# A change to a kernel

A Trainium2 kernel in raw Bass. Each change is traced through the code before it is run; then its result is given, and at the end why.

## The inputs

From the reference program:

~~~python
D_MODEL = 1024
BATCH = 1
SEQ = 256
DEPTH = 2
CHUNK = 64
N_MIXERS = 2
HEAD_SIZE = 64
N_HEADS = D_MODEL // HEAD_SIZE
D_FF = 4 * D_MODEL
CONV_WIDTH = 3
D_DECAY_LORA = 64
D_AAA_LORA = 64
D_MV_LORA = 32
D_GATE_LORA = 160
N_CONV_LAYERS = (DEPTH + 1) // 2
N_RWKV_LAYERS = DEPTH // 2
N_VRES = max(N_RWKV_LAYERS - 1, 0)
N_MOD = 6
NORM_EPS = 1e-6
GN_EPS = 64e-5
Q_BLOCK = 128
HEAD_DIM = 64
A_HEADS = D_MODEL // HEAD_DIM
A_KV_HEADS = 4
IDX_HEADS = 8
IDX_DIM = 64
TOPK_MAX = 256
B_HEADS = D_MODEL // HEAD_DIM
D_FF_2 = 4 * D_MODEL
ROPE_THETA = 10000.0
EPS = 1e-6
N_A = DEPTH // 2
N_B = DEPTH - N_A
A_Q = A_HEADS * HEAD_DIM
A_KV = A_KV_HEADS * HEAD_DIM
A_QI = IDX_HEADS * IDX_DIM
A_IN = A_Q + 2 * A_KV + A_QI + IDX_DIM + IDX_HEADS
A_SPLITS = [A_Q, A_Q + A_KV, A_Q + 2 * A_KV, A_Q + 2 * A_KV + A_QI, A_Q + 2 * A_KV + A_QI + IDX_DIM]
B_QK = B_HEADS * HEAD_DIM
B_KV_IN = 2 * B_QK + B_HEADS
_drawn_inputs = setup_inputs
def setup_inputs(seed=0):
    out = dict(first_inputs(seed))
    for name, value in second_inputs(seed + 1).items():
        if name != "x":
            out[name + "_2"] = value
    return out
def setup_inputs(seed=0):
    import zlib
    import numpy as np
    out = dict(_drawn_inputs(seed))
    spreads = {}
    factors = {'rw_w1': 6.603,
     'rw_w2': 5.769,
     'rw_a0': 2.797,
     'rw_a1': 3.127,
     'rw_a2': 2.884,
     'rw_ln_w': 2.964,
     'rw_ln_b': 4.306,
     'g_kv_2': 29.45,
     'g_attn_b_2': 28.976,
     'g_mlp_2': 4.816,
     'g_final_2': 30.468}
    for name, (base, spread) in spreads.items():
        noise = np.random.default_rng([zlib.crc32(name.encode()), seed]).standard_normal(out[name].shape)
        drawn = base * np.exp(spread * noise) if base else spread * noise
        out[name] = __import__('jax').numpy.asarray(drawn.astype(out[name].dtype))
    for name, factor in factors.items():
        out[name] = (out[name] * factor).astype(out[name].dtype)
    return out
~~~

## The kernel

This version passes the check below. Parts that the changes do not touch are left out, as marked.

~~~python
import itertools
from contextlib import ExitStack
import concourse.bass as bass
import numpy as np
from concourse import mybir
ALU = mybir.AluOpType
ACT = mybir.ActivationFunctionType
F32 = mybir.dt.float32
F32R = mybir.dt.float32r
AX_X = mybir.AxisListType.X
P = 128
SEQ = 256
# ... lines 13 to 19 left out
PAIRS = HEADS // 2
SLOTS = PAIRS // 2
CHUNK = 64
CHUNKS = SEQ // CHUNK
# ... lines 24 to 52 left out
def constant_table():
# ... lines 54 to 81 left out
    tok = np.arange(QT)[None, :, None] * P + i[:, None, None]
# ... lines 83 to 86 left out
def build(nc, A, out):
    with ExitStack() as ctx:
# ... lines 89 to 137 left out
        def c_(name):
            lo, hi = CONST_COLS[name]
            i = max(i for i in range(3) if CONST_AT[i] <= lo)
            return const[i][:, lo - CONST_AT[i]:hi - CONST_AT[i]]
        ident, mean_w, ones_w, head_ones, head_mean, rot_w = (c_(n) for n in ("ident", "mean", "ones", "head_ones", "head_mean", "rot"))
        level_t = c_("level_t").rearrange("p (j q) -> p j q", j=6)
# ... lines 144 to 189 left out
        PACKED = [P, 2, CHUNKS, CHUNK]
        DOUBLE = [P, 2, CHUNKS, 2 * CHUNK]
# ... lines 192 to 202 left out
        v_tok, inv_t, bk_tok = [], [], []
# ... lines 204 to 207 left out
        nb_t, nk_t = ([pair_new(f"{n}{i}", DOUBLE) for i in range(2)] for n in ("nb_t", "nk_t"))
# ... lines 209 to 213 left out
        n_m = [scratch_new(f"n_m{i}", PACKED) for i in range(2)]
# ... lines 215 to 218 left out
        t1 = at("t1", PACKED, rstd_off)
# ... lines 220 to 250 left out
        acc_all = ctx.enter_context(nc.psum_tensor("acc", [P, 2, 2, 2, SEQ], F32))
        acc = [acc_all[:, i % 2, i // 2, :, :] for i in range(4)]
        un_pair = ctx.enter_context(nc.psum_tensor("un", [P, 2, 2, SEQ], F32))
        side_pair = ctx.enter_context(nc.psum_tensor("side", [P, 2, 2, SEQ], F32))
        un = [un_pair[:, i, :, :] for i in range(2)]
# ... lines 256 to 270 left out
        def flat(b):
            return b[:, :, :].rearrange("p a s -> p (a s)")
        def bank4(b):
            return b[:, :, :].rearrange("p a s -> p (a s)").rearrange("p (c q) -> p c q", c=CHUNKS)
# ... lines 275 to 306 left out
        U_RWV = add_dense(A["rw_w_rkv"][0, 2], D)
# ... lines 308 to 332 left out
        BESIDE_SLOT = (U_RWV + 2, U_RWV + 3)
# ... lines 334 to 341 left out
        SLOT_SET = (2, 0, 1, 0)
# ... lines 343 to 374 left out
        hi_made, lo_made, unit_done, un_free = (sem(n) for n in ("hi_made", "lo_made", "unit_done", "un_free"))
# ... lines 376 to 445 left out
        for n, step in enumerate(wkv_prepare):
# ... lines 447 to 452 left out
        def late(m, j):
            return joined(m, j)[:, :, 1, :]
        def wkv_steps(slot):
            for step, j, q in WKV_STEPS:
                chain_step = step in ("rhs", "u", "sy")
                if 0 <= slot - chain_step < SLOTS:
                    yield step, slot - chain_step, j, q
# ... lines 460 to 467 left out
        def pair_banks(b, p):
            if b == 0 and p == 1:
                return acc[2], acc[3]
            return (acc[0], acc[1]) if p < (PAIRS_BESIDE if b else A_BESIDE) else (un[0], un[1])
        four_banks = (acc[3], acc[2], acc[3], un[0])
        def two_pairs(b, at_=0):
            return flat(b)[:, at_:at_ + P].rearrange("p (q s) -> p q s", q=2)
        def half_bank(b, at_):
            return flat(b)[:, 2 * P * at_:2 * P * (at_ + 1)].rearrange("p (c q) -> p c q", c=CHUNKS)
# ... lines 477 to 483 left out
        def _(sp):
            def load_unit(u):
                if u >= NSTAGE:
                    sp.wait_ge(lo_made, 2 * (u - NSTAGE + 1))
                if u == BESIDE_SLOT[0] + NSTAGE:
                    sp.wait_ge(sem("y_done"), CHUNKS)
                if u == BESIDE_SLOT[1] + NSTAGE:
# ... lines 491 to 560 left out
        g_done, v_done, gk_done, tok_done, tok_out, inv_ready, lak_ready, chain_input = (
            sem(n) for n in ("g_done", "v_done", "gk_done", "tok_done", "tok_out", "inv_ready", "lak_ready", "chain_input"))
# ... lines 563 to 578 left out
        def _(pool):
# ... lines 580 to 582 left out
            def link(ins):
                count[0] += 1
                ins.then_inc(chain, 1)
                pool.wait_ge(chain, count[0])
# ... lines 587 to 607 left out
            def build_ar(s):
                if s == 2:
                    pool.wait_ge(lo_made, 2 * (BESIDE_SLOT[1] + 1))
# ... lines 611 to 615 left out
                G.tensor_tensor(m[:, :, 1:CHUNK], nkk[:, :, 1:CHUNK], wc[:, :, 0:CHUNK - 1], ALU.mult)
                link(G.tensor_tensor(m[:, :, CHUNK:2 * CHUNK], in_chunks(rw_r[:, t, :]), wc, ALU.mult))
# ... lines 618 to 634 left out
                G.tensor_tensor(rw_v[:, t, :], rw_v[:, t, :], g_wkv[:, t, :], ALU.mult).then_inc(bonus_gated, 1)
            def group_add(j):
                pool.wait_ge(scaled, j + 1)
                pool.wait_ge(bonus_gated, j + 1)
                t = slice(*GN_GROUPS[j])
                G.tensor_tensor(rw_k[:, t, :], rw_k[:, t, :], rw_v[:, t, :], ALU.add).then_inc(group_done, 1)
            pool.wait_ge(const_mid_in, 16)
            for s in range(SLOTS):
# ... lines 643 to 656 stand in the diff
                if s >= 2:
                    group_gate(s - 2)
                    group_add(s - 2)
                gate_products(s)
            group_weigh(2)
            group_gate(2)
            group_gate(3)
            group_add(2)
# ... lines 665 to 667 left out
            for r in range(N_ROPE):
# ... lines 669 to 674 left out
                if r in (ROPE_K, ROPE_Q, ROPE_Q + 1):
                    u = U_QA + 1 + r - ROPE_K
                    pool.wait_ge(rope_done, r + 1)
                    pool.wait_ge(lo_made, 2 * u)
                    for s in range(2):
# ... lines 680 to 682 left out
                        ins.then_inc(lo_made, 1)
# ... lines 684 to 692 left out
        def _(act):
            A_ = nc.scalar.activation
            def split_half(u, s):
# ... lines 696 to 703 left out
                if u == U_F:
                    A_(four_of(w_hi[u % 2], half), four_times(stage[u % NSTAGE], half), ACT.Copy).then_inc(hi_made, 1)
                    return
                A_(w_hi[u % 2][:, half, 0:n], stage[u % NSTAGE][:, half, 0:n], ACT.Copy).then_inc(hi_made, 1)
# ... lines 708 to 712 left out
            def link(ins):
                count[0] += 1
                ins.then_inc(chain, 1)
                act.wait_ge(chain, count[0])
# ... lines 717 to 735 left out
            def scale_high(n, a):
                if n in TURNED:
                    act.wait_ge(rms_ready, QT * n + a + 1)
                    A_(x_piece(xs_of(n), a, 1), x_piece(x, a, 1), ACT.Copy, scale=rms[:, a:a + 1]).then_inc(xs_high_made, 1)
# ... lines 740 to 777 left out
            def tiles_high(n, tiles, dst, gain_):
                for t in tiles:
# ... lines 780 to 782 left out
                    elif dst is z_hi:
                        act.wait_ge(h_lo_made, H_BASE[n] + h_lows(n, t if t < 4 else t + 2))
                    A_(dst[:, t, :], raw_tile(t), ACT.Copy, scale=gain_[:, t:t + 1]).then_inc(h_hi_made, 1)
# ... lines 786 to 813 left out
            def norm_split(n, gain_, shift, later=None, between=None):
                base = H_BASE[n]
                for t in range(KT):
# ... lines 817 to 824 left out
                    A_(h_hi[:, t, :], tmp[:, t, :], ACT.Copy).then_inc(h_hi_made, 1)
                if later is not None:
                    split(later)
            def row_copy(r, low, high):
                act.wait_ge(row_done, r + 1)
                A_(gate_rows[r][:, 0:HALF], flat(low), ACT.Copy)
                A_(gate_rows[r][:, HALF:D], flat(high), ACT.Copy).then_inc(row_out, 1)
            def z_split(zc, j):
                act.wait_ge(zf_ready, zf_count(zc))
                A_(z_hi[:, 2 * j:2 * j + 2, :], zf[zc % 2][:], ACT.Copy).then_inc(z_hi_made, 1)
            def evac(u, v, dst, scale=1.0):
                act.wait_ge(unit_done, u + 1)
                A_(dst, un[v % 2][:], ACT.Copy, scale=scale).then_inc(un_free, 1)
            def mlp(m, n_next, gain_next=None):
                u, v, zc = U_MLP[m], V_MLP[m], Z_MLP[m]
                for g in range(GROUPS):
                    for j in range(UPD):
                        uu = u + 2 * UPD * g + j
                        if m == 0:
                            act.wait_ge(unit_done, uu + 1)
                            A_(relu_b[j % 2][:], un[(v + j) % 2][:], ACT.Relu).then_inc(relu_ready, 1)
                        else:
                            act.wait_ge(unit_done, uu + 1)
                            A_(up_sum[j % 2][:], up_pair[j % 2][:, :, 1, :], ACT.Copy).then_inc(low_copied, 1)
# ... lines 849 to 859 left out
                        if g == 0 and m >= 2:
# ... lines 861 to 864 left out
                            elif j == 2:
# ... lines 866 to 871 left out
                    elif n_next in DEFERRED:
# ... lines 873 to 875 left out
            def copy_set(i):
# ... lines 877 to 885 left out
                A_(ada_row[i % 2][:], ada_sums(i)[:, i % 2, :], ACT.Copy).then_inc(ada_copied, 1)
# ... lines 887 to 894 left out
            for j in range(12):
# ... lines 896 to 902 left out
                if j == 9:
                    row_copy(0, acc[0], acc[1])
# ... lines 905 to 908 left out
            def mix_split(m):
                act.wait_ge(mix_ready, m + 1)
                A_(mix_dst[m // KT][:, m % KT, :], mixf[:, m % 4, :], ACT.Copy).then_inc(mix_hi, 1)
# ... lines 912 to 918 left out
            def wkv_build(s):
                if s:
                    act.wait_ge(built, s)
                t = slice(2 * s, 2 * s + 2)
                A_(w_cum[:], rw_c[:, t, :], ACT.Exp, scale=-DECAY).then_inc(exp_ready, 1)
                A_(w_inv[:], rw_c[:, t, :], ACT.Exp, scale=DECAY).then_inc(exp_ready, 1)
            def lora1_outs():
                act.wait_ge(lora1_done, 1)
                A_(lora_tok[:, :, 0:RD], side_row[:, :, 0:RD], ACT.Tanh).then_inc(lora1_out, 1)
                A_(lora_tok[:, :, RD:P], side_row[:, :, RD:P], ACT.Copy).then_inc(lora1_out, 1)
# ... lines 929 to 931 left out
            def lora1_turned_out():
                act.wait_ge(lora1_turned, 1)
                A_(lora_h[:, 0:2, :], stat_ps[:, :, :], ACT.Copy).then_inc(lora1_out, 1)
                A_(lora_h[:, 2, :], misc[:, 0, :], ACT.Copy).then_inc(lora1_out, 1)
            def lora2_outs(half):
                for n in range(4):
# ... lines 938 to 940 left out
                    A_(rw_a[:, t, :], acc[n // 2][:, n % 2, :], ACT.Sigmoid, bias=vecT[:, VEC_A0 + t:VEC_A0 + t + 1]).then_inc(lora2_out, 1)
                    A_(rw_c[:, t, :], acc[2 + n // 2][:, n % 2, :], ACT.Sigmoid, bias=vecT[:, VEC_W0 + t:VEC_W0 + t + 1]).then_inc(lora2_out, 1)
# ... lines 943 to 953 left out
            for j in range(8):
# ... lines 955 to 973 left out
                if j == 7:
# ... lines 975 to 977 left out
                    wkv_build(0)
                    inverse_norms(1)
            evac(U_RWV, V_RKV + 8, rw_v[:, 0:2, :])
            for k in range(4):
                act.wait_ge(lora2_done, 4 + k + 1)
                A_(g_wkv[:, 2 * k:2 * k + 2, :], acc[k][:], ACT.Copy).then_inc(lora2_out, 1)
            split(U_RWV + 2)
            evac(U_RWV + 1, V_RKV + 9, rw_v[:, 2:4, :])
            chunk_ends = rw_c[:].rearrange("p (t two) (c s) -> p two t c s", two=2, c=CHUNKS)[:, :, :, :, CHUNK - 1]
# ... lines 987 to 990 left out
            def cross_operands(s, half):
                if half == 0:
                    act.wait_ge(built, s + 1)
                    if s == 0:
                        act.wait_ge(lo_made, 2 * (BESIDE_SLOT[1] + 1))
                    if s >= 2:
                        act.wait_ge(y_done, CHUNKS * (s - 1))
                A_(ar_crossed[s][HEAD[1 - half]], ar[SLOT_AR[s]][HEAD[half], 1, :, :], ACT.Copy).then_inc(chain_input, 1)
            def value_evac(j, bank):
                act.wait_ge(unit_done, U_RWV + j + 1)
                act.wait_ge(sem("rw_ready"), 2)
                A_(rw_v[:, 2 * j:2 * j + 2, :], bank[:], ACT.Copy).then_inc(un_free, 1)
            def beside_steps(slot, n):
# ... lines 1004 to 1014 left out
                if slot < SLOTS and n in CROSSED_AT[min(slot, 1)]:
                    cross_operands(slot, CROSSED_AT[min(slot, 1)].index(n))
            def rw_split(j):
# ... lines 1018 to 1021 left out
                act.wait_ge(y_done, CHUNKS * (SLOTS - 1 if j < 2 else SLOTS))
                A_(z_hi[:, 2 * j:2 * j + 2, :], rw_k[:, 2 * j:2 * j + 2, :], ACT.Copy).then_inc(z_hi_made, 1)
            def group_step(step, j):
                t = slice(*GN_GROUPS[j])
                if step == "high":
                    rw_split(j)
                elif step == "square":
                    act.wait_ge(y_out, CHUNKS * (j + 1))
                    A_(rw_kk[:, t, :], y_wkv[:, t, :], ACT.Square).then_inc(ycsq_ready, 1)
                elif step == "ln":
                    act.wait_ge(gn_var_done, j + 1)
                    link(A_(rw_kk[:, t, :], gn_bank[:, :, :], ACT.Ln, bias=eps_group))
                elif step == "exp":
                    link(A_(rw_kk[:, t, :], rw_kk[:, t, :], ACT.Exp, scale=-0.5))
                elif step == "square_root":
                    A_(rw_r[:, t, :], rw_kk[:, t, :], ACT.Square).then_inc(gv_root, 1)
                else:
                    act.wait_ge(bonus_ready, j + 1)
                    for t in (2 * j, 2 * j + 1):
                        ins = A_(rw_v[:, t, :], rw_v[:, t, :], ACT.Identity, bias=vecT[:, VEC_LNB + t:VEC_LNB + t + 1])
                    ins.then_inc(bonus_shifted, 1)
# ... lines 1043 to 1054 stand in the diff
                            A_(late(x_crossed[to, q, :, :].rearrange("p c s -> p (c s)"), j),
                               late(inv_t[SLOT_SET[s]][rows, q, 2:4, :].rearrange("p c s -> p (c s)"), j), ACT.Copy)
                        act.wait_ge(t1_done, 10 * s + 2 * (j - 1) + q + 1)
                        A_(t1[:, q, :, :].rearrange("p (k c) s -> p k (c s)", k=2), level_banks(q, 0), ACT.Copy).then_inc(t1_out, 1)
                    elif step == "t1":
                        act.wait_ge(t1_done, 10 * s + 2 * (j - 1) + q + 1)
                        A_(t1[:, q, :, :], half_bank(acc[q], 0), ACT.Copy).then_inc(t1_out, 1)
# ... lines 1062 to 1067 stand in the diff
                    elif step == "u":
                        if 0 < j < CHUNKS - 1:
                            act.wait_ge(state_ready, (CHUNKS - 1) * s + j)
                            for m in range(2):
                                ins = A_(state_kept[:, m, :], state[(j - 1) % 2][:, m, :], ACT.Copy, scale=w_end[:, 2 * s + m, j:j + 1])
                            ins.then_inc(kept_ready, 1)
                        act.wait_ge(u_done, CHUNKS * s + j + 1)
                        A_(wkv_u[:], two_pairs(stat_ps, P), ACT.Copy).then_inc(u_out, 1)
# ... lines 1076 to 1101 left out
            def pair_scale(b, p):
                act.wait_ge(sum_ready, b + p + 1)
                for o in range(2):
                    m = pair_probs[p % 2][:, o, QUERY[0]]
                    ins = A_(m, m, ACT.Copy, scale=pair_stat[p % 2][:, 2, 0, o:o + 1])
                ins.then_inc(p0_ready, 1)
            def pair_turned_out(b, p):
# ... lines 1109 to 1111 left out
                for o in range(2):
                    ins = A_(pair_turned[:, o, :, :], flat((stat_ps, misc)[o])[:, 0:3 * P].rearrange("p (c q) -> p c q", c=3), ACT.Copy)
                ins.then_inc(pt_out, 1)
            def four_high(b, j):
                act.wait_ge(pv_done, b + 2 * j + 2)
                A_(z_hi[:, 2 * j:2 * j + 2, :], four_banks[j][:], ACT.Copy).then_inc(z_hi_made, 1)
            def rope_load(u, v, r, n, scale=1.0):
# ... lines 1119 to 1121 left out
                A_(rope_in[r % 2][:, 0:n, :], un[v % 2][:, 0:n, :], ACT.Copy, scale=scale).then_inc(un_free, 1)
            rope_load(U_KI, V_A, ROPE_KI, 1)
            split(U_KI + 2)
            for j in range(2):
                rope_load(U_QI + j, V_A + 1 + j, ROPE_QI + j, 2)
                if j == 1:
                    act.wait_ge(rope_done, ROPE_KI + 1)
                    A_(ki_fm[HD:P, 0, :], ki_fm[0:HD, 0, :], ACT.Copy).then_inc(ki_copied, 1)
                split(U_QI + j + 2)
            rope_load(U_KA, V_A + 3, ROPE_K, 2)
            def score_relus(qt):
                act.wait_ge(score_done, qt + 1)
                for n in range(IDX_HEADS // 2):
# ... lines 1135 to 1137 left out
                    A_(score_r[n % 2][:, :, 0:KEYS[qt]], acc[n][:, :, 0:KEYS[qt]], ACT.Relu).then_inc(score_relu, 1)
# ... lines 1139 to 1143 left out
            for a in range(QT):
                ins = A_(vA_tok[:, a, :], un[(V_A + 4) % 2][:, a, :], ACT.Copy, scale=rms_both[:, a:a + 1])
# ... lines 1146 to 1153 left out
            for o, src in enumerate(HEAD):
                for to in HEAD:
                    A_(by_tile[to, :, o, :], kA_fm[src, :, :], ACT.Copy).then_inc(kdup_ready, 1)
# ... lines 1157 to 1189 left out
            A_(root_row, flat(acc[0])[:, 0:SEQ], ACT.Copy).then_inc(root_row_out, 1)
# ... lines 1191 to 1195 left out
            def value_out(m):
# ... lines 1197 to 1200 left out
                for a in range(QT):
                    ins = A_(vB_tok[:, a, UC * j:UC * (j + 1)], un[(V_B + m) % 2][:, a, :], ACT.Copy, scale=rms[:, a:a + 1])
                ins.then_inc(un_free, 1)
            for m in range(1, B_BESIDE - 1):
                split(U_F + m + 2)
                if m in (3, 4):
                    for r in range(4):
                        act.wait_ge(f_bcast, m - 2)
                        A_(cum_k[:, 8 * (m - 3) + 2 * r:8 * (m - 3) + 2 * r + 2, :], acc[r][:], ACT.Copy).then_inc(cumk_ready, 1)
# ... lines 1210 to 1236 left out
        def _(dve):
# ... lines 1238 to 1240 left out
            def link(ins):
                count[0] += 1
                ins.then_inc(chain, 1)
                dve.wait_ge(chain, count[0])
            def split_half(u, s):
# ... lines 1246 to 1250 left out
                if u == U_F:
                    V.tensor_tensor(four_of(w_lo[u % 2], half), four_times(stage[u % NSTAGE], half), four_of(w_hi[u % 2], half).bitcast(F32),
                                    ALU.subtract).then_inc(lo_made, 1)
                    return
                V.tensor_tensor(w_lo[u % 2][:, half, 0:n], stage[u % NSTAGE][:, half, 0:n], w_hi[u % 2][:, half, 0:n].bitcast(F32),
                                ALU.subtract).then_inc(lo_made, 1)
# ... lines 1257 to 1466 left out
            V.tensor_copy(vecT[:], flat(un[0])[:, 0:N_VEC]).then_inc(un_free, 1)
# ... lines 1468 to 1512 left out
            for j in range(12):
# ... lines 1514 to 1516 left out
                else:
# ... lines 1518 to 1521 left out
                    V.tensor_tensor(u_pad[:, t0:t0 + 2, 2:PADT], un[(V_CONV + j) % 2][:], tmp[:, t0:t0 + 2, :], ALU.mult).then_inc(un_free, 1)
# ... lines 1523 to 1591 left out
            for j in range(8):
# ... lines 1593 to 1603 left out
                if j == 5:
                    dve.wait_ge(lora2_out, 16)
                    dve.wait_ge(const_mid_in, 16)
                    for t in range(KT):
                        ins = V.tensor_tensor_scan(rw_c[:, t, :], c_("resets"), rw_c[:, t, :], 0.0, ALU.mult, ALU.add)
                    ins.then_inc(cum_ready, 1)
                if j == 6:
                    for k in range(4):
                        dve.wait_ge(ss_done, k + 1)
                        V.tensor_scalar(tmp[:, 2 * k:2 * k + 2, :], acc[k][:], 1e-24, None, ALU.max).then_inc(ss_ready, 1)
# ... lines 1614 to 1622 left out
            V.tensor_tensor(first_ar[:, :, 1:CHUNK], nkk[:, :, 1:CHUNK], wc[:, :, 0:CHUNK - 1], ALU.mult)
            link(V.tensor_tensor(first_ar[:, :, CHUNK:2 * CHUNK], by_chunk(rw_r[:, 0:2, :]), wc, ALU.mult))
# ... lines 1625 to 1627 left out
            dve.wait_ge(lo_made, 2 * (BESIDE_SLOT[0] + 1))
# ... lines 1629 to 1639 left out
            bc4 = lambda m, n: m.unsqueeze(1).to_broadcast([P, n, m.shape[-1]])
            in_line = lambda m: m.rearrange("p c s -> p (c s)")
# ... lines 1642 to 1645 left out
            def group_step(step, j):
                t = slice(*GN_GROUPS[j])
                s, r = rw_a[:, t, :], rw_kk[:, t, :]
                if step == "low":
                    rw_split(j)
                elif step == "bonus":
                    dve.wait_ge(bonus_done, j + 1)
                    V.tensor_tensor(rw_v[:, t, :], bonus_bank[:, :, :], rw_v[:, t, :], ALU.mult).then_inc(bonus_ready, 1)
                elif step == "add_eps":
                    dve.wait_ge(gv_root, j + 1)
                    V.scalar_tensor_tensor(out=s, in0=gn_bank[:, :, :], scalar=GN_EPS, in1=rw_r[:, t, :], op0=ALU.add, op1=ALU.mult).then_inc(eps_added, 1)
                elif step == "root":
# ... lines 1658 to 1662 left out
            def keep_y(s, c):
                dve.wait_ge(y_done, CHUNKS * s + c + 1)
                cols = slice(CHUNK * c, CHUNK * (c + 1))
                V.tensor_copy(y_wkv[:, 2 * s, cols], two_pairs(misc, P)[:, 0, :])
                for rows, to in zip(HEAD, HEAD[::-1]):
                    ins = V.tensor_copy(y_wkv[to, 2 * s + 1, cols], two_pairs(misc, P)[rows, 1, :])
                ins.then_inc(y_out, 1)
            for slot in range(SLOTS + 1):
                for n, (step, s, j, q) in enumerate(wkv_steps(slot)):
                    xt, xn = inv_t[SLOT_SET[s]][:, q, :, :], inv_x[:, q, :, :]
                    if step == "gram":
                        dve.wait_ge(g_done, s + 1)
                        raw_n = acc[q][:, :, :].rearrange("p a s -> p (a s)").rearrange("p (c q) -> p c q", c=CHUNKS)
# ... lines 1676 to 1697 stand in the diff
                            k = (CHUNKS - 1) * s + c
                            if c:
                                dve.wait_ge(kept_ready, (CHUNKS - 2) * s + c)
                            dve.wait_ge(s_done, k + 1)
                            for m in range(2):
                                last, new_s = w_end[:, 2 * s + m, c:c + 1], two_pairs(misc)[:, m, :]
                                if c == 0:
# ... lines 1705 to 1711 left out
                    elif step == "u" and j:
# ... lines 1713 to 1731 left out
            def rope(r, n, dst, bank=misc):
                dve.wait_ge(rot_done, r + 1)
                link(V.tensor_tensor(dst, bank[:, 0:n, :], bc4(sin_root, n), ALU.mult))
                dve.wait_ge(cos_done, r + 1)
                V.tensor_tensor(dst, dst, rope_c[:, 0:n, :], ALU.add).then_inc(rope_done, 1)
            def pair_sums(b, p):
# ... lines 1738 to 1740 left out
                for o in range(2):
                    y, lg = flat(pair_banks(b, p)[o]), pair_logit[p % 2][:, o, :]
# ... lines 1743 to 1796 left out
            V.tensor_tensor(sin_root, c_("sin"), flat(acc[0])[:, 0:SEQ], ALU.mult)
            V.tensor_tensor(cos_root, c_("cos"), flat(acc[0])[:, 0:SEQ], ALU.mult).then_inc(tables_made, 1)
# ... lines 1799 to 1813 left out
            def rope_query(j):
                rope(ROPE_Q + j, 2, q_fm[:, 2 * j:2 * j + 2, :], un[(V_A + 5 + j) % 2])
# ... lines 1816 to 1821 left out
            for p in range(PAIRS):
# ... lines 1823 to 1837 left out
                if p == 2:
                    dve.wait_ge(lo_made, 2 * (U_QA + 4))
# ... lines 1840 to 1851 left out
            V.tensor_tensor(f_z[:], un[V_B % 2][:, 0, :], root_row, ALU.mult).then_inc(un_free, 1)
# ... lines 1853 to 1863 left out
            def query_key_out(m):
                dve.wait_ge(unit_done, U_F + m + 1)
                dve.wait_ge(un_free, freed(V_B + m - 1))
                y, r = un[(V_B + m) % 2][:], bc4(root_row, 2)
# ... lines 1868 to 1901 left out
        def _(pe):
# ... lines 1903 to 1910 left out
            def unit(u, bank, xs, ready=None, tokens=False, first=True, last=True, kts=range(KT)):
                xh, xl = xs
                wh, wl = w_hi[u % 2], w_lo[u % 2]
                for kt in kts:
                    if kt % (KT // 2) == 0:
                        pe.wait_ge(lo_made, 2 * u + kt // (KT // 2) + 1)
# ... lines 1917 to 1928 left out
            def up_unit(u, pair, ready=None):
                wh, wl = w_hi[u % 2], w_lo[u % 2]
                for kt in range(KT):
                    if kt % (KT // 2) == 0:
                        pe.wait_ge(lo_made, 2 * u + kt // (KT // 2) + 1)
# ... lines 1934 to 1942 left out
            def wide_unit(u, j, ready=None, first=True, last=True, blocks=range(QT), rows=range(KT // 2)):
                h, k = j // 2, j % 2
                wh, wl = w_hi_wide[u % 2], w_lo_wide[u % 2]
                for a in blocks:
                    y, q = flat(acc[2 * h + a]), slice(P * a, P * a + P)
                    for i in rows:
                        kt = KT // 2 * k + i
                        if a == 0:
                            if i % 2 == 0:
                                pe.wait_ge(lo_made, 2 * u + i // 2 + 1)
# ... lines 1953 to 2070 left out
            def mlp(m, n):
                u, v, zc = U_MLP[m], V_MLP[m], Z_MLP[m]
                for g in range(GROUPS):
                    for j in range(UPD):
                        ready = h_ready(n) if g == 0 and j == 0 else None
                        if m == 0:
                            free_bank(v + UPD * g + j)
                            unit(u + 2 * UPD * g + j, un[(v + j) % 2], (h_hi, h_lo), ready)
# ... lines 2079 to 2099 left out
            flat0 = flat(un[0])
# ... lines 2101 to 2108 left out
            unread(un[(V_CONV + 1) % 2], 5)
            for j in range(12):
                free_bank(V_CONV + j)
                unit(U_CONV_IN + j, un[(V_CONV + j) % 2], (h_hi, h_lo), h_ready(N_CONV) if j == 0 else None)
                ada_piece(S_CONV + j)
                if j == 9:
                    pe.wait_ge(ada_added, 3)
                    row_of_columns(0, mods[0][:, 16:24], acc[0], acc[1])
# ... lines 2117 to 2148 left out
            def lora2_products(half):
# ... lines 2150 to 2154 left out
                for n in range(4):
                    t = 4 * half + n
                    MM(acc[n // 2][:, n % 2, :], lora_a2[RD:RD + RA, P * t:P * t + P], lora_h[RD:RD + RA, 0, :], start=True, stop=True)
                    ins = MM(acc[2 + n // 2][:, n % 2, :], lora_w2[0:RD, P * t:P * t + P], lora_h[0:RD, 0, :], start=True, stop=True)
# ... lines 2159 to 2166 left out
            for j in range(10):
# ... lines 2168 to 2170 left out
                unit(U_RWK + j, un[(V_RKV + j) % 2], ((h_hi, h_lo), (z_hi, z_lo), (h_hi, h_lo))[j // 4],
# ... lines 2172 to 2176 left out
                if j == 6:
                    pe.wait_ge(lora2_out, 16)
                    pe.wait_ge(const_mid_in, 16)
                    for k in range(4):
                        pe.wait_ge(kksq_ready, k + 1)
                        for m in range(2):
                            ins = MM(acc[k][:, m, :], head_ones, tmp[:, 2 * k + m, :], start=True, stop=True)
                        ins.then_inc(ss_done, 1)
                if j == 8:
                    for t in range(KT):
                        if t % 2 == 0:
                            pe.wait_ge(ss_ready, t // 2 + 1)
                        MM(acc[t // 2][:, t % 2, :], lora_g2a[:, P * t:P * t + P], lora_h[:, 1, :], start=(t % 2 == 0), stop=False, skip_group_check=True)
                    for t in (0, 2, 4, 6, 1, 3, 5, 7):
                        rows = slice(32 * (t // 2), 32 * (t // 2) + 32)
                        ins = MM(acc[t // 2][:, t % 2, :], lora_g2b[rows, t % 2, :], lora_h[rows, 2, :], start=False, stop=True, skip_group_check=True)
# ... lines 2193 to 2205 left out
            def group_step(step, j):
                if step == "bonus":
                    if j < 2:
                        pe.wait_ge(tok_out, 4 * (j + 2) + 4)
# ... lines 2210 to 2215 left out
                if j < 2:
                    pe.wait_ge(tok_out, 4 * (j + 2) + 3)
# ... lines 2218 to 2228 left out
            def by_head(out_, lhs, rhs, start=True, stop=True, cross=False):
                for rows, to in zip(HEAD, HEAD[::-1] if cross else HEAD):
                    ins = MM(out_[to], lhs[rows], rhs[rows], start=start, stop=stop, skip_group_check=True)
                return ins
            def last_of_y(i, c):
                for m in range(2):
                    ins = by_head(two_pairs(misc, P)[:, m, :], wkv_u[:, m, :], nb_t[i][:, m, c, CHUNK:2 * CHUNK], start=False)
                ins.then_inc(y_done, 1)
            for slot in range(SLOTS + 1):
                for n, (step, s, j, q) in enumerate(wkv_steps(slot)):
                    i, k_, r_ = s % 2, SLOT_SET[s], SLOT_AR[s]
                    if step in ("gram", "tok", "t1", "dx"):
                        xt, xn = inv_t[k_][:, q, :, :], inv_x[:, q, :, :]
                    if step == "gram":
                        if q == 0:
                            pe.wait_ge(built, s + 1)
                            pe.wait_ge(const_mid_in, 16)
                            pe.wait_ge(tok_out, 4 * s)
                            if s == SLOTS - 1:
# ... lines 2248 to 2250 left out
                            for c in range(CHUNKS):
                                for m in range(2):
                                    ins = by_head(half_bank(un[m], 1)[:, c, :], v[:, m, c, :], eye_centered, cross=m == 1)
                            ins.then_inc(v_done, 1)
                            if s:
                                pe.wait_ge(inv_ready, 12 * s)
                            for c in range(CHUNKS):
                                for m in range(2):
                                    ins = by_head(bank4(acc[m])[:, c, :], b_fm[:, m, c, :], ar[r_][:, m, c, :], cross=m == 1)
                            ins.then_inc(g_done, 1)
                        else:
                            for c in range(CHUNKS):
                                for m in range(2):
                                    ins = by_head(bank4(acc[2 + m])[:, c, :], k_fm[:, m, c, :], ar[r_][:, m, c, :], cross=m == 1)
                            ins.then_inc(gk_done, 1)
                    elif step == "tok":
                        if q == 0:
                            pe.wait_ge(tok_out, 4 * s + 2)
                        for c in range(CHUNKS):
                            for m in range(2):
                                ins = by_head(half_bank(un[m], q)[:, c, :], (b_fm, k_fm)[q][:, m, c, :], eye, cross=m == 1)
                        if q:
# ... lines 2273 to 2278 stand in the diff
                        if j in CROSSED_LEVELS:
                            for c in range(2):
                                for k in range(2):
                                    ins = by_head(level_bank(q, k, 0)[:, c, :], level_n[:, 2 * k + c, :], xn[:, 2 * k + c, :], cross=k == 1)
                        else:
                            for c in range(CHUNKS):
# ... lines 2285 to 2292 stand in the diff
                                for k, x_of in enumerate((xt[:, c, :], x_crossed[:, q, c, :])):
# ... lines 2294 to 2300 stand in the diff
                        before = state[(c - 1) % 2]
                        ar_of = (ar[r_][:, 0, c, :], ar_crossed[s][:, c, :])
                        rhs_, u_, s_, y_ = two_pairs(stat_ps), two_pairs(stat_ps, P), two_pairs(misc), two_pairs(misc, P)
                        if step == "rhs":
                            if c == 0:
                                pe.wait_ge(inv_ready, 12 * s + 12)
                                pe.wait_ge(tok_out, 4 * s + 4)
                                pe.wait_ge(lak_ready, 2 * s + 2)
                                pe.wait_ge(un_free, freed(V_RKV + 11))
                            for m in range(2):
                                ins = by_head(rhs_[:, m, :], nk_t[i][:, m, c, 0:CHUNK], v_tok[k_][:, m, c, :], start=(m == 0), stop=(c == 0))
                            if c:
                                pe.wait_ge(state_ready, (CHUNKS - 1) * s + c)
                                if c == 1:
                                    pe.wait_ge(chain_input, 3 + 2 * s + 2)
                                for m in range(2):
                                    ins = by_head(rhs_[:, m, :], ar_of[m][:, 0:CHUNK], before[:, m, :], start=False)
                            ins.then_inc(rhs_done, 1)
                            if c:
                                last_of_y(i, c - 1)
                        elif step == "u":
                            pe.wait_ge(rhs_out, k + 1)
                            for m in range(2):
                                ins = by_head(u_[:, m, :], inv_t[k_][:, m, c, :], wkv_rhs[:, m, :])
                            ins.then_inc(u_done, 1)
                        else:
                            if k:
                                pe.wait_ge(y_out, k)
                            if c < CHUNKS - 1:
                                for m in range(2):
                                    by_head(s_[:, m, :], bk_tok[k_][:, m, 1, c, :], v_tok[k_][:, m, c, :], start=(m == 0), stop=False)
                            for m in range(2):
                                by_head(y_[:, m, :], v_tok[k_][:, m, c, :], nk_t[i][:, m, c, CHUNK:2 * CHUNK],
                                        start=(m == 0 and c == CHUNKS - 1), stop=False)
                                if c:
                                    by_head(y_[:, m, :], before[:, m, :], ar_of[m][:, CHUNK:2 * CHUNK], start=False, stop=False)
                            pe.wait_ge(u_out, k + 1)
                            if c < CHUNKS - 1:
                                for m in range(2):
                                    ins = by_head(s_[:, m, :], bk_tok[k_][:, m, 0, c, :], wkv_u[:, m, :], start=False)
# ... lines 2341 to 2347 left out
                    if slot == SLOTS:
# ... lines 2349 to 2359 left out
            unread(un[V_MLP[1] % 2], 2)
# ... lines 2361 to 2368 left out
            def pair_products(b, p, q_, k_):
                if p and (b or p > 1):
                    pe.wait_ge(logits_read, b + p)
                for qt in range(QT):
                    for o, rows in enumerate(HEAD):
                        ins = MM(flat(pair_banks(b, p)[o])[:, QUERY[qt]], q_[rows, P * qt:P * qt + P], k_[rows, 0:KEYS[qt]], start=True, stop=True)
                ins.then_inc(qk_done, 1)
            def pair_turns(b, p):
# ... lines 2377 to 2380 left out
                for o in range(2):
                    for n in range(PACK // P):
                        ins = nc.tensor.transpose(flat((stat_ps, misc)[o])[:, P * n:P * n + P], pair_probs[p % 2][:, o, P * n:P * n + P], ident)
# ... lines 2384 to 2399 left out
            def a_unit(k, tokens=False):
# ... lines 2401 to 2403 left out
                unit(U_KI + k, un[(V_A + k) % 2], h_tiles, tokens=tokens)
            def index_scores(qt):
# ... lines 2406 to 2410 left out
                for h in range(IDX_HEADS):
                    lo = HD * (h % 2)
                    ins = MM(acc[2 * (h // 4) + h % 2][:, h // 2 % 2, 0:KEYS[qt]], qi_fm[lo:lo + HD, h // 2, P * qt:P * qt + P],
                             ki_fm[lo:lo + HD, 0, 0:KEYS[qt]], start=True, stop=True)
                ins.then_inc(score_done, 1)
            def a_half(k, n, tokens=False):
# ... lines 2417 to 2420 left out
                unit(U_KI + k, un[(V_A + k) % 2], h_tiles, tokens=tokens, kts=HALVES[n])
            def rot_query(j):
                v = V_A + 5 + j
                pe.wait_ge(un_free, freed(v))
                MM(un[v % 2][:], rot_w, rope_in[(ROPE_Q + j) % 2][:], start=True, stop=True).then_inc(rot_done, 1)
# ... lines 2426 to 2430 left out
            pe.wait_ge(lo_made, 2 * U_KI + 2)
            wh, wl = w_hi[U_KI % 2], w_lo[U_KI % 2]
            bank = un[V_A % 2]
# ... lines 2434 to 2521 left out
            pe.wait_ge(lo_made, 2 * U_F + 2)
# ... lines 2523 to 2590 left out
~~~

## The check

Each version is built for the chip and then run in the instruction-level simulator with its race detector on. The run must end, and the outputs must be finite and agree with the reference within bounds. A version can fail by a data race, a semaphore race, a deadlock, NaN or inf, wrong values, a read of memory that it has not written, or a refusal by the build. The simulator fills memory that was never written with NaN and refuses most reads of bytes that still belong to an earlier tile. The race detector takes semaphore waits and drains, with what follows from them, as order. Queue order serves between TensorE's matmuls and transposes, except in the row-tile case below; on another engine it does not order a compute instruction's write after an earlier compute instruction's read, whatever the distance. It also counts as data races, when nothing orders them, two engines on one PSUM bank and 32-partition quadrant, reads included; two matmuls from different row tiles of one tiling mode into one bank and quadrant; and two Pool instructions in which different Q7 cores both read or both write the same 16 partitions, the cores being counted from each operand's start partition. A wait on an engine's compute instruction covers its earlier compute instructions. Most reads of SBUF or PSUM bytes last written under another tensor's name are refused, padding included.

## Change 1, to the kernel above

~~~diff
--- before.py
+++ after.py
@@ -643,14 +643,14 @@
                 for j in WKV_LEVELS[1:]:
                     for q in range(2):
                         if j == 2:
-                            pool.wait_ge(inv_ready, 12 * s + q + 1)
+                            pool.wait_ge(tok_out, 4 * s + q + 1)
                         else:
                             pool.wait_ge(t1_done, 10 * s + 2 * (j - 3) + q + 1)
                         G.tensor_tensor(n_m[(j - 1) % 2][:, q, :, :], nb_t[s % 2][:, q, :, 0:CHUNK],
                                         level_t[:, j, :].unsqueeze(1).to_broadcast([P, CHUNKS, CHUNK]), ALU.mult).then_inc(nm_ready, 1)
-                    if j == (2 if s else 4) and s + 1 < SLOTS:
+                    if j == (3 if s else 4) and s + 1 < SLOTS:
                         build_bk(s + 1)
-                    if j == (3 if s else 5) and s + 1 < SLOTS:
+                    if j == (4 if s else 5) and s + 1 < SLOTS:
                         build_ar(s + 1)
                     if j == 4 and s >= 2:
                         group_weigh(s - 2)
@@ -1043,12 +1043,13 @@
             for slot in range(SLOTS + 1):
                 for n, (step, s, j, q) in enumerate(wkv_steps(slot)):
                     if step == "gram":
-                        act.wait_ge(v_done, s + 1)
-                        act.wait_ge(lo_made, 2 * (BESIDE_SLOT[0] + 1))
-                        A_(v_tok[SLOT_SET[s]][:, q, :, :], half_bank(un[q], 1), ACT.Copy).then_inc(tok_out, 1)
-                    elif step == "tok":
-                        if q == 1 and s + 1 < SLOTS:
-                            wkv_build(s + 1)
+                        if q == 0:
+                            act.wait_ge(v_done, s + 1)
+                            act.wait_ge(lo_made, 2 * (BESIDE_SLOT[0] + 1))
+                            for m in range(2):
+                                A_(v_tok[SLOT_SET[s]][:, m, :, :], half_bank(un[m], 1), ACT.Copy)
+                            act.wait_ge(g_done, s + 1)
+                        A_(nb_t[s % 2][:, q, :, 0:CHUNK], bank4(acc[q])[:, :, 0:CHUNK], ACT.Copy).then_inc(tok_out, 1)
                     elif step == "t1" and j in CROSSED_LEVELS:
                         act.wait_ge(inv_ready, 12 * s + 2 * (j - 1) + q + 1)
                         for rows, to in zip(HEAD, HEAD[::-1]):
@@ -1062,6 +1063,8 @@
                         if j == 1:
                             act.wait_ge(tok_done, s + 1)
                             A_(bk_tok[SLOT_SET[s]][:, q, :, :, :].rearrange("p b c s -> p (b c s)"), flat(un[q]), ACT.Copy).then_inc(tok_out, 1)
+                            if q == 1 and s + 1 < SLOTS:
+                                wkv_build(s + 1)
                     elif step == "rhs":
                         act.wait_ge(rhs_done, CHUNKS * s + j + 1)
                         A_(wkv_rhs[:], two_pairs(stat_ps), ACT.Copy).then_inc(rhs_out, 1)
@@ -1676,22 +1679,22 @@
                         V.tensor_tensor(xt, raw_n[:, :, 0:CHUNK], bc4(level_t[:, 0, :], CHUNKS), ALU.mult)
                         link(V.tensor_tensor(n_m[0][:, q, :, :], raw_n[:, :, 0:CHUNK], bc4(level_t[:, 1, :], CHUNKS), ALU.mult))
                         V.tensor_tensor(xt, xt, bc4(eye, CHUNKS), ALU.add)
-                        link(V.tensor_tensor(nb_t[s % 2][:, q, :, :], raw_n, bc4(c_("masks"), CHUNKS), ALU.mult))
+                        link(V.tensor_tensor(nb_t[s % 2][:, q, :, CHUNK:2 * CHUNK], raw_n[:, :, CHUNK:2 * CHUNK], bc4(c_("masks")[:, CHUNK:2 * CHUNK], CHUNKS), ALU.mult))
                         V.transpose(in_line(xn), in_line(xt)).then_inc(inv_ready, 1)
-                    elif step == "tok":
-                        dve.wait_ge(gk_done, s + 1)
-                        V.tensor_tensor(nk_t[s % 2][:, q, :, :], bank4(acc[2 + q]), bc4(c_("masks"), CHUNKS), ALU.mult).then_inc(lak_ready, 1)
                     elif step == "dx":
                         dve.wait_ge(dx_done, 10 * s + 2 * (j - 1) + q + 1)
                         if j in CROSSED_LEVELS:
                             x_, dx = late_by_bank(xt.rearrange("p (k c) s -> p k (c s)", k=2), j), late_by_bank(level_banks(q, 1), j)
                         else:
-                            x_, dx = late(in_line(xt), j), late(flat(acc[2 + q])[:, 2 * P:4 * P], j)
+                            x_, dx = late(in_line(xt), j), late(flat(acc[q])[:, 2 * P:4 * P], j)
                         ins = V.tensor_tensor(x_, dx, x_, ALU.add)
                         if j < WKV_LEVELS[-1]:
                             link(ins)
                             ins = V.transpose(in_line(xn), in_line(xt))
                         ins.then_inc(inv_ready, 1)
+                        if j == 1:
+                            dve.wait_ge(gk_done, s + 1)
+                            V.tensor_tensor(nk_t[s % 2][:, q, :, :], bank4(acc[2 + q]), bc4(c_("masks"), CHUNKS), ALU.mult).then_inc(lak_ready, 1)
                     elif step == "sy":
                         c = j
                         if c < CHUNKS - 1:
@@ -2273,6 +2276,8 @@
                             ins.then_inc(tok_done, 1)
                     elif step == "t1":
                         pe.wait_ge(inv_ready, 12 * s + 2 * (j - 1) + q + 1)
+                        if j == 2:
+                            pe.wait_ge(lak_ready, 2 * s + q + 1)
                         if j > 1:
                             pe.wait_ge(nm_ready, 8 * s + 2 * (j - 2) + q + 1)
                         level_n = n_m[(j - 1) % 2][:, q, :, :]
@@ -2285,8 +2290,6 @@
                                 ins = by_head(half_bank(acc[q], 0)[:, c, :], level_n[:, c, :], xn[:, c, :])
                         ins.then_inc(t1_done, 1)
                     elif step == "dx":
-                        if j == 1:
-                            pe.wait_ge(lak_ready, 2 * s + q + 1)
                         pe.wait_ge(t1_out, 10 * s + 2 * (j - 1) + q + 1)
                         if j in CROSSED_LEVELS:
                             for c in range(2):
@@ -2294,7 +2297,7 @@
                                     ins = by_head(late(level_bank(q, k, 1)[:, c, :], j), t1[:, q, 2 * k + c, :], late(x_of, j), cross=k == 1)
                         else:
                             for c in range(CHUNKS):
-                                ins = by_head(late(half_bank(acc[2 + q], 1)[:, c, :], j), t1[:, q, c, :], late(xt[:, c, :], j))
+                                ins = by_head(late(half_bank(acc[q], 1)[:, c, :], j), t1[:, q, c, :], late(xt[:, c, :], j))
                         ins.then_inc(dx_done, 1)
                     else:
                         c, k = j, CHUNKS * s + j
~~~

### Trace

1. The diff, hunk by hunk.
- Pool: for j == 2 the wait becomes `tok_out >= 4*s + q + 1`; n_m is now made from `nb_t[s % 2][:, q, :, 0:CHUNK]`; build_bk and build_ar move one level later for s >= 1.
- Activation gram: both v_tok copies run at q == 0, then a new copy moves `bank4(acc[q])[:, :, 0:CHUNK]` into nb_t low columns; one tok_out increment per q. The "tok" branch goes.
- Activation dx, j == 1: `wkv_build(s + 1)` arrives after the q == 1 bk_tok copy.
- Vector gram: nb_t is written only in columns 64 to 127. nk_t moves from "tok" to dx j == 1. Uncrossed dx reads acc[q], second half.
- TensorE: the lak_ready wait moves from dx j == 1 to t1 j == 2; uncrossed dx writes acc[q], second half.

2. Values of n_m. Before, nb_t low columns held raw times mask; now they hold raw. Pool multiplies by `level_t[:, j, :]`. Vector forms level 1 from raw_n with `level_t[:, 1, :]` and no mask, so a level mask alone selects its blocks there. Other printed readers of nb_t use `CHUNK:2 * CHUNK` (last_of_y and y_). The low half has no other printed reader, and the mask for the high half is sliced to match. If the level masks lie inside the strict triangle, the product is unchanged. Lines 54 to 81 are left out, but the level-1 use is of the same form. Values hold.

3. tok_out counting. Per slot before: gram q0 and q1 give 2, dx j == 1 gives 2 more, so 4. After: gram q0 gives 1, q1 gives 2, dx gives 3 and 4. The waits `4 * s + 2` (tok), `4 * s + 4` (rhs) and group_step's 4*(j+2)+3 and +4 keep totals. TensorE "tok" q == 0 overwrites un[m] half q; tok q == 1 overwrites the half that held v. Both v_tok copies precede the q == 0 nb_t copy on Activation, and a wait on an instruction covers its earlier ones, so 4s+2 covers both. Slot s+1's gram waits `tok_out >= 4 * s` of its own s, covering bk_tok copies.

4. Who shares acc[q] at gram? TensorE writes acc[q] and increments g_done. Vector reads `raw_n` from acc[q] after `g_done >= s + 1`. Activation now reads `bank4(acc[q])` after the same g_done. acc_all is [P, 2, 2, 2, SEQ] F32, each acc[i] being 2*256*4 = 2048 bytes, one bank on 128 partitions. Is any order placed between these two reads? Vector gram for q == 0 performs three tensor reads of raw_n, then inv_ready. Activation's printed sequence for q == 0: v_done, lo_made, two copies, g_done, nb_t copy. No wait on inv_ready there. For an order Activation→Vector, Vector would wait on tok_out: the lines shown in Vector gram between `dve.wait_ge(g_done, s + 1)` and the operations are `raw_n` and then the hunk; the hunk starts at line 1676 right after raw_n at 1675, and its first line is the tensor_tensor on xt. No tok_out wait stands there.

5. Does the rule count two readers? The Trainium skill's PSUM page says ScalarE-read with VectorE-read on one bank and quadrant raises a collision, and the check counts reads included. Question: does something indirect order them, for s = 0, q = 0? Vector's instruction waits only g_done >= 1; Activation waits v_done, lo_made >= 2*(BESIDE_SLOT[0]+1), g_done >= 1. The lo_made increments for that unit come from the Vector or Pool queues, on earlier work; Vector itself waits the same lo_made at line 1625's vicinity before the loop, so it does not follow the gram reads. Nothing places the Activation read after Vector's reads. For q == 1, Activation reads acc[1] after its q == 0 copy; Vector reads acc[1] after its q == 0 transposes; neither waits on the other.

6. Could the passing code have had the same concurrency? Before, Activation's gram read only un[q] while Vector read acc[q]; different banks. Before, "tok" read acc[2 + q] on Vector alone. So the shared bank arrives with this change. In slot 0, both engines are released by the same g_done >= 1, with Activation delayed by two [P, 4, 64] copies: 256 elements each, against Vector's three 256-element reads, two of them with links. Overlap in time is likely, though the detector needs only the absence of order.

7. nb_t writers. Vector writes columns 64 to 127 and Activation 0 to 63 of the same tensor: disjoint bytes. Reuse at s = 2 of nb_t[0] low: the former reader is Pool's last n_m product for s = 0 (j == 5, nm_ready to 8). Activation's write waits v_done >= 3, which TensorE issues after `tok_out >= 8`, after slot 1's work, and its t1 for s = 0 needed nm_ready up to 8. Ordered. Pool j == 2 of slot s waits tok_out 4s+q+1, covering the nb_t write.

8. Pool n_m writes. j == 2 writes n_m[1], whose previous reader is slot s-1's t1 j == 4 (n_m[(j - 1) % 2] = n_m[1]). Formerly inv_ready 12s+q+1 carried that order through g_done. Now tok_out 4s+q+1 comes after g_done >= s+1, and TensorE issued g_done after `inv_ready >= 12 * s`. Order is carried. n_m[0] at j == 3 waits t1_done 10s + q + 1, the reader of level 1. Closed.

9. dx now writes acc[q] second half. After gram, acc[q] holds raw. t1 j == 1 writes acc[q] first half after inv_ready 12s+q+1, which covers Vector's reads but not Activation's nb_t read. Question: does t1 j == 1 order after Activation's read? TensorE "tok" q == 0 waits `tok_out >= 4s + 2`; if tok precedes t1 in WKV_STEPS (left out), it is covered, both q included. Then dx j == 1 needs t1_out, and Vector reads acc[q] after dx_done; the next t1 j waits inv_ready, ordered. Activation's t1 copy of acc[q] precedes dx by t1_out. These close.

10. nk_t moved: Vector reads acc[2 + q] at dx j == 1 after gk_done; crossed levels write level_bank, plausibly acc[2 + q], and t1 j == 2 waits lak_ready 2s+q+1. Increment counts stay at two per slot. If level_bank(q, k) spans other banks, lines left out decide. build_bk overwriting b/k operands moved later, after t1_done of a later level; wkv_build(s+1) waits `built >= s + 1`, which is an earlier build, and Pool's later build(s+1) waits on exp_ready; Pool's levels 2 to 3 need t1_done of levels that follow dx j == 1, so no circular wait shows.

11. Weighing. Certain on every schedule: Activation's nb_t copy and Vector's raw_n reads touch acc[q] in all quadrants with only g_done before both. The other accesses close on printed lines. The run is forecast to be stopped as a PSUM bank conflict, the first occurrence at slot 0. Whether a left-out line orders them is unlikely, as both branches are printed whole from the g_done wait onward.

Verdict before the run: it fails with a data race (chance of passing: 6 in 100).

### Result

The version failed with a data race.

~~~text
PsumBankConflict: PSUM bank conflict (core 0): DVE READ(acc) and the earlier Activation READ(acc) both use PSUM bank 0, partitions 0-31, and nothing orders them: the earlier instruction is Activation instruction #311 and engine DVE is only synchronized with Activation instructions through #305.
Prior Instruction I-1572 : ACT Activation wait:S[g_done]>=1 out=[dt.float32@nb_t0_133_set:[[1024, 128], [128, 4], [1, 64]]] in=[dt.float32@acc_set:[[2048, 128], [128, 4], [1, 64]], 0, 1, 0] func=ActivationFunctionType.Copy  update:S[tok_out]++1
Current Instruction I-4163 : DVE TensorTensor wait:S[g_done]>=1 out=[dt.float32@inv_t2_190_set:[[512, 128], [1, 256]]] in=[dt.float32@acc_set:[[2048, 128], [128, 4], [1, 64]], dt.float32@const1_64_set+256:[[1152, 128], [0, 4], [1, 64]]] op=AluOpType.mult 
~~~

## Trying a fix

Steps 4 and 5 already found it. The message's Activation #311 is the nb_t0 copy for s = 0, q = 0, and I-4163 is Vector's first `raw_n` product into inv_t2; both wait only `g_done >= 1` and read PSUM bank 0. One reader must wait; Vector waiting on tok_out also orders t1's later overwrite of `acc[q]`.

~~~diff
--- before.py
+++ after.py
@@ -1676,4 +1676,5 @@
                     if step == "gram":
                         dve.wait_ge(g_done, s + 1)
+                        dve.wait_ge(tok_out, 4 * s + q + 1)
                         raw_n = acc[q][:, :, :].rearrange("p a s -> p (a s)").rearrange("p (c q) -> p c q", c=CHUNKS)
                         V.tensor_tensor(xt, raw_n[:, :, 0:CHUNK], bc4(level_t[:, 0, :], CHUNKS), ALU.mult)
~~~

Each slot raises tok_out four times, the first two at the nb_t copies, so 4 * s + q + 1 holds Vector until the copy of the same bank has ended. The inv_ready that follows carries this order to t1 and to the next gram. Activation's copy needs no gram result of Vector in that slot, so no printed cycle appears. Left-out beside steps could close one, and the level masks, also left out, could still spoil values. Chance of passing: 83 in 100.

The patched version passed the check.

The run confirms the order: the check passes with Vector's three `raw_n` reads in each gram step behind Activation's copy of the same bank, q = 1 included. The patched version was not run on a chip. The patch cures the fault and keeps the whole change. It gives up the overlap of Vector's gram products with the `v_tok` copies and the `nb_t` copy of the same q. The moves of `build_bk`, `build_ar` and `wkv_build` were not tested alone.

## Why change 1 failed

The deciding rule is the check's own: two engines on one PSUM bank and quadrant need an order, reads included, and a shared wait on the producer gives none. Before the change, separate banks protected these lines, so no wait was needed. On a chip, by the Trainium skill's PSUM page, overlapping ScalarE and VectorE reads of one bank and quadrant raise `PSUM_COLLISION` and mostly return wrong data.

The trace in hindsight. Steps 4 and 5 decided it. Step 10 is false in "Pool's levels 2 to 3 need t1_done of levels that follow dx j == 1": j == 2 waits on `tok_out`, and j == 3 waits `t1_done >= 10 * s + q + 1`, the level-1 t1, which precedes that dx. Step 6 misplaces "Activation delayed by two [P, 4, 64] copies": they stand before the `g_done` wait and need `v_done` and `lo_made`, and the TensorE matmuls that raise `v_done` stand before the `g_done` products. Steps 1 and 3 put Activation's j == 1 `bk_tok` copy, with its `tok_out` increments and the `wkv_build(s + 1)` after it, at dx; the printed `if j == 1:` stands under `elif step == "t1":`. Step 1's "n_m is now made from" names a line that the diff leaves unchanged. Step 2 counts `y_` among the readers of `nb_t`: the printed `y_` products under "sy" read `nk_t`, and of the two it names only `last_of_y` reads `nb_t`.

Step 9's tok-before-t1 order, and step 10's `exp_ready` wait and bank guess, rest on left-out lines, so step 11's "The other accesses close on printed lines" claimed too much. In the patched version t1 j == 1 no longer depends on step 9's guess: its `inv_ready` wait now follows Activation's copy through Vector's `tok_out` wait. The failing run settles the missing order for q = 0; its message does not reach step 5's q = 1 pair, which the patch orders as well. The passing run showed no second fault.

To carry over. When a change gives a second engine an access to a PSUM bank and 32-partition quadrant that another engine also uses, reads included, look for an order between the two accesses, from waits or drains and what follows from them; a shared wait on the producer does not order them.
